# A change to a kernel

A Trainium2 kernel in raw Bass. Each change is traced through the code before it is run; then its result is given, and at the end why.

## The inputs

From the reference program:

~~~python
D_MODEL = 1024
BATCH = 1
SEQ = 256
DEPTH = 2
CHUNK = 64
N_MIXERS = 2
N_ATTN_LAYERS = (DEPTH + 1) // 2
N_REC_LAYERS = DEPTH // 2
N_HEADS = 16
HEAD_DIM = D_MODEL // N_HEADS
LEFT_CHUNKS = 8
BAND_CHUNKS = LEFT_CHUNKS + 1
BAND = BAND_CHUNKS * CHUNK
MAX_REL_DIST = 128
N_REL = 2 * MAX_REL_DIST + 1
NEG_INF = -1e30
D_RNN = D_MODEL
N_RG_BLOCKS = 8
RG_BLOCK = D_RNN // N_RG_BLOCKS
CONV_WIDTH = 4
RG_C = 8.0
D_FF = 4 * D_MODEL
RMS_EPS = 1e-6
DEPTH_2 = 1
N_MEM = 256
EPS = 1e-6
GLA_HEADS = 4
GLA_DK = D_MODEL // (2 * GLA_HEADS)
GLA_DV = D_MODEL // GLA_HEADS
GLA_RANK = 16
GLA_GATE_NORM = 16.0
GLA_CHUNK = 64
DSA_HEADS = 8
DSA_KV_HEADS = 2
DSA_HD = D_MODEL // DSA_HEADS
IDX_HEADS = 8
IDX_DIM = 64
TOPK_MAX = 256
Q_BLOCK = 128
REL_BUCKETS = 32
REL_MAX_DIST = 128
X_HEADS = 4
X_HD = D_MODEL // X_HEADS
N_BRANCH = 3
W_IN_COLS = 11352
_drawn_inputs = setup_inputs
def setup_inputs(seed=0):
    out = dict(first_inputs(seed))
    for name, value in second_inputs(seed + 1).items():
        if name != "x":
            out[name + "_2"] = value
    return out
def setup_inputs(seed=0):
    import zlib
    import numpy as np
    out = dict(_drawn_inputs(seed))
    spreads = {}
    factors = {'rec_b_ga': 21.372,
     'rec_b_gx': 5.686,
     'g_mem_2': 8.0,
     'b_gla_a_2': 8.0,
     'g_gla_2': 8.0,
     'rel_bias_2': 6.223}
    for name, (base, spread) in spreads.items():
        noise = np.random.default_rng([zlib.crc32(name.encode()), seed]).standard_normal(out[name].shape)
        drawn = base * np.exp(spread * noise) if base else spread * noise
        out[name] = __import__('jax').numpy.asarray(drawn.astype(out[name].dtype))
    for name, factor in factors.items():
        out[name] = (out[name] * factor).astype(out[name].dtype)
    return out
~~~

## The kernel

This version passes the check below. Parts that the changes do not touch are left out, as marked.

~~~python
from contextlib import ExitStack
from math import log
import numpy as np
import concourse.bass as bass
from concourse import mybir
P = 128
S = 256
D = 1024
NC = D // P
F32 = mybir.dt.float32
F32R = mybir.dt.float32r
ALU = mybir.AluOpType
ACT = mybir.ActivationFunctionType
AX = mybir.AxisListType.X
RAW, HIS = 5, 3
PITCH = 383
TILE = 2048
NEG = -1e30
GONE = -3e38
TAKEN = -3.4e38
VEC = [("norm_mix", 16), ("norm_mlp", 16), ("norm_final", 8), ("rec_b_in", 16), ("rec_conv_w", 32),
       ("rec_conv_b", 8), ("rec_b_ga", 8), ("rec_b_gx", 8), ("rec_a_param", 8), ("rec_b_o", 8),
       ("g_pre_2", 8), ("g_post_2", 8), ("g_mem_2", 8), ("b_gla_a_2", 4), ("g_gla_2", 2)]
VCOL = {}
for _name, _n in VEC:
    VCOL[_name] = sum(n for _, n in VEC[:len(VCOL)])
NV = sum(n for _, n in VEC)
def mlp_plan(n):
    out = [(f"w1_{n}", 0)]
    for i in range(1, 16):
        out += [(f"w1_{n}", i), (f"w2_{n}", i - 1)]
    return out + [(f"w2_{n}", 15)]
def plan():
    out = [("wv", i) for i in range(4)] + [("wk", 0), ("wq", 0)]
    for i in range(1, 4):
        out += [("wk", i), ("wq", i)]
# ... lines 37 to 51 left out
PLAN = plan()
class Count:
    def __init__(self, sem):
        self.sem, self.n = sem, 0
def build(nc, A, out):
    ctx = ExitStack()
    PE, ACTE, DVE, POOL, SP = nc.tensor, nc.scalar, nc.vector, nc.gpsimd, nc.sync
    def sem(name):
        return Count(ctx.enter_context(nc.semaphore(name)))
# ... lines 61 to 63 left out
    c_in = sem("inputs")
    c_tab, c_tab2, c_toep, c_toep2, c_out = sem("tab"), sem("tab2"), sem("toep"), sem("toep2"), sem("out")
    c_gw, c_late, c_mem, c_one, c_vec = sem("gatew"), sem("late"), sem("mem"), sem("one"), sem("vec")
    c_x0, c_x1, c_x2, c_x3 = sem("x0"), sem("x1"), sem("x2"), sem("x3")
    waited = {}
    def wait(eng, *toks):
        for tok in toks:
            if tok is None:
                continue
            c, n = tok
            if waited.get((id(eng), id(c)), 0) < n:
                waited[(id(eng), id(c))] = n
                eng.wait_ge(c.sem, n)
    def inc(ins, c, k=1):
        c.n += k
        ins.then_inc(c.sem, k)
        return (c, c.n)
    def act(o, i, f, after=(), **k):
        wait(ACTE, *after)
        return inc(ACTE.activation(o, i, f, **k), c_act)
    def dve(op, *a, after=(), **k):
        wait(DVE, *after)
        return inc(op(*a, **k), c_dve)
    def pool(op, *a, after=(), **k):
        wait(POOL, *after)
        return inc(op(*a, **k), c_pool)
    def last_pe(ins):
        return inc(ins, c_pe)
    base = (nc.sbuf_base + 63) // 64 * 64
    top = [base]
    def region(n):
        at = top[0]
        top[0] += n
        assert top[0] <= nc.sbuf_usable_end, top[0]
        return at
    def place(name, off, free, dt=F32):
        return nc.alloc_sbuf_tensor_at(name, [P] + list(free), dt, offset=off)
    o_raw = region(RAW * 4 * TILE)
    o_hi = region(HIS * 4 * TILE)
    o_slot = [region(8192) for _ in range(15)]
    raw = [place(f"raw_{i}", o_raw + i * 8192, [TILE]) for i in range(RAW)]
    lo = [place(f"lo_{i}", o_raw + i * 8192, [TILE], F32R) for i in range(RAW)]
    hi = [place(f"hi_{i}", o_hi + i * 8192, [TILE], F32R) for i in range(HIS)]
    def slot(name, i, free=(NC, S), dt=F32, off=0):
        return place(name, o_slot[i] + off, free, dt)
    def small(name, free, dt=F32):
        n = 4
        for f in free:
            n *= f
        return place(name, region((n + 31) // 32 * 32), free, dt)
    vec = small("vec", [NV])
    ones = small("ones", [P])
    ident = small("ident", [P])
    gmask = small("gmask", [P])
    reset = small("reset", [S])
    sq = [small(f"sq{i}", [S]) for i in range(4)]
    rms_t = small("rms_t", [S])
    rstd = small("rstd", [S])
    L = [small(f"L{i}", [512]) for i in range(2)]
    PT = [small(f"PT{i}", [512]) for i in range(2)]
    stat = small("stat", [16, 8])
    o_tmp = region(5 * 1024)
    tmp = [place(f"tmp{i}", o_tmp + 1024 * i, [S]) for i in range(5)]
    epsc = small("epsc", [1])
    dec = small("dec", [4, 4])
    bank = [ctx.enter_context(nc.psum_tensor(f"bank{i}", [P, 512], F32)) for i in range(8)]
    def gain(name, j):
        return vec[:, VCOL[name] + j:VCOL[name] + j + 1]
    issued, cut, used = [0], [0], [0]
    hi_tok, lo_tok, raw_tok, w_tok = {}, {}, {}, {}
    def issue_dma(u):
        name, i = PLAN[u]
        if u >= RAW:
            wait(SP, w_tok[u - RAW])
        raw_tok[u] = inc(SP.dma_start(raw[u % RAW][:, :], A[name][i]), c_raw[u % RAW], 16)
    def cut_hi(u):
        if u >= HIS:
            wait(ACTE, w_tok[u - HIS])
        wait(ACTE, raw_tok[u])
        hi_tok[u] = inc(ACTE.activation(hi[u % HIS][:, :], raw[u % RAW][:, :], ACT.Copy), c_hi)
    def cut_lo(u):
        r, h, l = raw[u % RAW], hi[u % HIS], lo[u % RAW]
        wait(DVE, hi_tok[u])
        lo_tok[u] = inc(DVE.tensor_tensor(l[:, :], r[:, :], h[:, :].bitcast(F32), ALU.subtract), c_lo)
    def advance():
        t = used[0]
        while issued[0] < min(t + RAW, len(PLAN)):
            issue_dma(issued[0])
            issued[0] += 1
        while cut[0] <= min(t, len(PLAN) - 1):
            cut_hi(cut[0])
            cut[0] += 1
        while len(lo_tok) < cut[0]:
            cut_lo(len(lo_tok))
        while cut[0] < min(t + HIS, len(PLAN)):
            cut_hi(cut[0])
            cut[0] += 1
    def take(name, i, run=True):
        t = used[0]
        assert PLAN[t] == (name, i), (PLAN[t], name, i)
        if run:
            advance()
        while len(lo_tok) <= t:
            cut_lo(len(lo_tok))
        wait(PE, lo_tok[t])
        return hi[t % HIS], lo[t % RAW]
    def ahead(n):
        while cut[0] < n:
            cut_hi(cut[0])
            cut[0] += 1
        while len(lo_tok) < n:
            cut_lo(len(lo_tok))
    def flush():
        while len(lo_tok) < cut[0]:
            cut_lo(len(lo_tok))
    def give(ins):
        w_tok[used[0]] = inc(ins, c_w)
        used[0] += 1
        return w_tok[used[0] - 1]
    def mm3(o, ah, al, bh, bl, start, stop, skip=False):
        PE.matmul(o, ah, bh, start=start, stop=False, skip_group_check=skip)
        PE.matmul(o, ah, bl, start=False, stop=False, skip_group_check=skip)
        return PE.matmul(o, al, bh, start=False, stop=stop, skip_group_check=skip)
    free = [None] * 8
    def block(tile, x, j, b, by_tokens, k):
        wh, wl = tile
        xh, xl = x
        o = bank[b][:, 0:S]
        if by_tokens:
            r = slice(j * P, (j + 1) * P)
            return mm3(o, xh[:, k, r], xl[:, k, r], wh[:, k * 256:(k + 1) * 256], wl[:, k * 256:(k + 1) * 256],
                       k == 0, k == NC - 1)
        c = k * 256 + j * 128
        return mm3(o, wh[:, c:c + P], wl[:, c:c + P], xh[:, k, :], xl[:, k, :], k == 0, k == NC - 1)
    def halves(name, i, x, banks, by_tokens):
        tile = []
        def half(j):
            if j == 0:
                tile.append(take(name, i, False))
            wait(PE, free[banks[j]])
            for k in range(NC):
                m = block(tile[0], x, j, banks[j], by_tokens, k)
            return last_pe(m) if j == 0 else give(m)
        return half
    def both(name, i, x, banks, evac, by_tokens, ready):
        tile = take(name, i)
        t = [None, None]
        if ready is None:
            for j in range(2):
                b = banks[j]
                wait(PE, free[b])
                for k in range(NC):
                    m = block(tile, x, j, b, by_tokens, k)
                t = last_pe(m) if j == 0 else give(m)
                free[b] = evac(j, bank[b][:, 0:S], t)
        else:
            wait(PE, free[banks[0]], free[banks[1]])
            for k in range(NC):
                wait(PE, ready[k])
                for j in range(2):
                    m = block(tile, x, j, banks[j], by_tokens, k)
                    if j == 0 and k == NC - 1:
                        t0 = last_pe(m)
            t1 = give(m)
            free[banks[0]] = evac(0, bank[banks[0]][:, 0:S], t0)
            free[banks[1]] = evac(1, bank[banks[1]][:, 0:S], t1)
    def cols(name, i, x, banks, evac, ready=None):
        both(name, i, x, banks, lambda j, ps, t: evac(2 * i + j, ps, t), False, ready)
    def toks(name, i, x, banks, evac, ready=None):
        both(name, i, x, banks, lambda j, ps, t: evac(i, j, ps, t), True, ready)
    def rows(name, i, n, xh, xl, part=None, done=None):
        wh, wl = take(name, i, part != 1)
        done = done or []
        for j in range(NC) if part is None else range(4 * part, 4 * part + 4):
            b = j // 2
            if i == 0:
                wait(PE, free[b])
            for k in range(2):
                c = k * 1024 + j * 128
                m = mm3(bank[b][:, (j % 2) * S:(j % 2 + 1) * S], wh[:, c:c + P], wl[:, c:c + P], xh[:, k, :], xl[:, k, :],
                        i == 0 and k == 0 and j % 2 == 0, i == n - 1 and k == 1, skip=True)
            if i == n - 1 and j % 2:
                done.append(last_pe(m) if j < NC - 1 else give(m))
        if i < n - 1 and part != 0:
            give(m)
        return done
    def in_steps(name, i, x, banks, evac, by_tokens=False):
        half = halves(name, i, x, banks, by_tokens)
        def step(j):
            if j == 0:
                advance()
            t = half(j)
            b = banks[j]
            ps = bank[b][:, 0:S]
            free[b] = evac(i, j, ps, t) if by_tokens else evac(2 * i + j, ps, t)
        return [lambda: step(0), lambda: step(1)]
    def load(dst, src):
        return inc(SP.dma_start(dst, src), c_in, 16)
    h = slot("h", 0)
    t_eps = dve(DVE.memset, epsc[:, :], 1e-6)
# ... lines 264 to 266 left out
    t_vec = inc(SP.dma_start(vec[:, :], A["vec"]), c_vec, 16)
    issue_dma(0)
    issued[0] = 1
    load(ident[:, :], A["ident"])
    relT = slot("relT", 14, [2, 16])
    selA = slot("selA", 14, [2, 384], off=256)
    selB = slot("selB", 14, [384], off=3584)
    relB = slot("relB", 14, [8], off=5120)
    load(relT[:, :, :], A["relT"])
    load(selA[:, :, :], A["selA"])
    load(selB[0:32, :], A["selB"])
    load(relB[0:32, :], A["rel_bias_2"])
    load(gmask[:, :], A["gmask"])
    t_in = load(reset[:, :], A["reset"])
    mem = slot("mem", 6)
    mh, ml = slot("mh", 12, dt=F32R), slot("ml", 13, dt=F32R)
    issue_dma(1)
    issued[0] = 2
    t_mem = inc(SP.dma_start(mem[:, :, :], A["memT"]), c_mem, 16)
    while issued[0] < RAW - 1:
        issue_dma(issued[0])
        issued[0] += 1
    sq_read = [None] * 4
    def logs():
        ACTE.preload_act_table_set("natural_log_exp_and_others")
    def mean_square(src, add=None, ready=None, after=(), hooks=()):
        acc, t_src, ts = sq[3], [], []
        t_acc = None
        for j in range(NC):
            t = ready[j] if ready else None
            if add is not None:
                done, bias = add
                i1 = bank[j // 2][:, (j % 2) * S:(j % 2 + 1) * S]
                if bias is None:
                    t = dve(DVE.tensor_tensor, src[:, j, :], i1, src[:, j, :], ALU.add, after=[done[j // 2]])
                else:
                    t = dve(DVE.scalar_tensor_tensor, out=src[:, j, :], in0=i1, scalar=gain(bias, j),
                            in1=src[:, j, :], op0=ALU.add, op1=ALU.add, after=[done[j // 2]])
                free[j // 2] = t
            t_src.append(t)
            if j == 0:
                t_acc = act(acc[:, :], src[:, j, :], ACT.Square, after=[t, sq_read[3], *after])
                continue
            t = act(sq[j % 3][:, :], src[:, j, :], ACT.Square, after=[t, sq_read[j % 3], *after])
            if j < 6:
                t_acc = pool(POOL.tensor_tensor, acc[:, :], acc[:, :], sq[j % 3][:, :], ALU.add, after=[t, t_acc])
                sq_read[j % 3] = t_acc
            else:
                ts.append(t)
        if hooks:
            hooks[0]()
        wait(PE, t_acc, free[6])
        sq_read[3] = last_pe(PE.matmul(bank[6][:, 0:S], ones[:, :], acc[:, :], start=True, stop=False))
        for j in (6, 7):
            wait(PE, ts[j - 6])
            t_ms = last_pe(PE.matmul(bank[6][:, 0:S], ones[:, :], sq[j % 3][:, :], start=False, stop=j == NC - 1))
            sq_read[j % 3] = t_ms
        if hooks:
            hooks[1]()
        t = act(rms_t[:, :], bank[6][:, 0:S], ACT.Ln, scale=1.0 / D, bias=epsc[:, 0:1], after=[t_ms, t_eps])
        free[6] = t
        t_r = act(rstd[:, :], rms_t[:, :], ACT.Exp, scale=-0.5, after=[t])
        return t_r, t_src
    def gained(src, name, g0, dst, t_src, after=()):
        return [dve(DVE.tensor_scalar, dst[:, j, :], src[:, j, :], gain(name, g0 + j), None, ALU.mult,
                    after=[t_src[j], *after]) for j in range(NC)]
    GROUPS = [(0, 1), (1, 2), (2, 4), (4, 6), (6, 8)]
    def spread(hg, t_g, x, t_r, after=(), mid=None):
        xh, xl = x
        ready, t_m = {}, {}
        def product(g):
            a, b = GROUPS[g]
            t_m[g] = dve(DVE.tensor_tensor, hg[:, a:b, :], hg[:, a:b, :], rstd[:, :].unsqueeze(1).to_broadcast([P, b - a, S]),
                         ALU.mult, after=[t_r, *t_g[a:b]])
        product(0)
        for g, (a, b) in enumerate(GROUPS):
            t = act(xh[:, a:b, :], hg[:, a:b, :], ACT.Copy, after=[t_m[g], *after])
            if g + 1 < len(GROUPS):
                product(g + 1)
            t = dve(DVE.tensor_tensor, xl[:, a:b, :], hg[:, a:b, :], xh[:, a:b, :].bitcast(F32), ALU.subtract, after=[t])
            for j in range(a, b):
                ready[j] = t
            if g == 2 and mid:
                mid()
        return ready
    def norm(src, name, g0, x, hg, add=None, ready=None, fill=None, after=(), hooks=(), preload=True, mid=None):
        if fill:
            half, banks, evac = fill
            f0 = half(0)
        if preload:
            logs()
        t_g = []
        if not hooks:
            flush()
        if ready and src is not hg and hooks:
            t_g = gained(src, name, g0, hg, [ready[j] for j in range(NC)], after)
        t_r, t_src = mean_square(src, add, ready, after, hooks)
        if fill:
            f1 = half(1)
        t_g = t_g or gained(src, name, g0, hg, t_src, after)
        out = spread(hg, t_g, x, t_r, after, mid)
        if fill:
            free[banks[0]] = evac(0, bank[banks[0]][:, 0:S], f0)
            free[banks[1]] = evac(1, bank[banks[1]][:, 0:S], f1)
        return out
    x = (slot("xh", 1, dt=F32R), slot("xl", 2, dt=F32R))
    hg = slot("hg", 2)
    wait(PE, t_one)
    wait(DVE, t_vec)
    tab_dram = A["scratch"]
    def tables():
        wait(PE, t_in)
        PE.matmul(bank[7][0:16, 0:384], relT[:, 0, :], selA[:, 0, :], start=True, stop=False)
        PE.matmul(bank[7][0:16, 0:384], relT[:, 1, :], selA[:, 1, :], start=False, stop=True)
        return last_pe(PE.matmul(bank[5][0:8, 0:384], relB[0:32, :], selB[0:32, :], start=True, stop=True))
    t_tm = []
    ready = norm(h, "norm_mix", 0, x, hg, ready=[t_h[j // 2] for j in range(NC)],
                 hooks=[lambda: None, lambda: (t_tm.append(tables()), ahead(1))], mid=lambda: ahead(2))
    def softmax_tail(Lb, tiles, mx, t_max, src_neg, st):
        t = t_max
        for n, (a, b) in enumerate(tiles):
            t = act(Lb[:, a:b], Lb[:, a:b], ACT.Exp, scale=-1.0, bias=st[:, n:n + 1], accum_out=st[:, 2 + n:3 + n],
                    after=[t_max])
        t = dve(DVE.reciprocal, st[:, 4:6], st[:, 2:4], after=[t])
        for n, (a, b) in enumerate(tiles):
            t2 = dve(DVE.tensor_scalar, Lb[:, a:b], Lb[:, a:b], st[:, 4 + n:5 + n], None, ALU.mult, after=[t])
        return t2
    TT = [(0, 256), (256, 384)]
    head_n = [0]
    L_free, PT_free = [None, None], [None, None]
    def scores(qT, kT, sb_):
        wait(PE, free[sb_])
        PE.matmul(bank[sb_][:, 0:256], qT[:, P:S], kT, start=True, stop=True)
        return last_pe(PE.matmul(bank[sb_][:, 256:384], qT[:, 0:P], kT[:, 0:P], start=True, stop=True, skip_group_check=True))
    def soft(t_s, sb_, bias, mask, t_b):
        n = head_n[0]
        head_n[0] += 1
        Lb, st = L[n % 2], stat[:, n % 16, :]
        if mask is None:
            for a, (o, e, c) in enumerate([(0, 256, 0), (256, 384, 128)]):
                t = dve(DVE.tensor_tensor_reduce, out=Lb[:, o:e], in0=bank[sb_][:, o:e], in1=bias[:, c:256], scale=-1.0,
                        scalar=3.4e38, op0=ALU.add, op1=ALU.min, accum_out=st[:, a:a + 1], after=[t_s, t_b, L_free[n % 2]])
            free[sb_] = t
        else:
            for a, (o, e, c) in enumerate([(0, 256, 0), (256, 384, 128)]):
                t = dve(DVE.tensor_tensor, Lb[:, o:e], bank[sb_][:, o:e], bias[:, c:256], ALU.add,
                        after=[t_s, t_b, L_free[n % 2]])
            free[sb_] = t
            for a, (o, e) in enumerate(TT):
                t = dve(DVE.tensor_tensor_reduce, out=Lb[:, o:e], in0=Lb[:, o:e], in1=mask[:, o:e], scale=-1.0,
                        scalar=3.4e38, op0=ALU.add, op1=ALU.min, accum_out=st[:, a:a + 1], after=[t])
        return n, softmax_tail(Lb, TT, None, t, None, st)
    def turn(n, t_p, pb, blocks, width):
        wait(PE, t_p, free[pb])
        for src, dst in blocks:
            m = PE.transpose(bank[pb][:, dst:dst + P], L[n % 2][:, src:src + P], ident[:, :])
        t = last_pe(m)
        L_free[n % 2] = t
        t2 = act(PT[n % 2][:, 0:width], bank[pb][:, 0:width], ACT.Copy, after=[t, PT_free[n % 2]])
        free[pb] = t2
        return t2
    CAUSAL = [(256, 0), (0, 128), (128, 256)]
    def weigh(n, t_t, o, V, lo_, hi_):
        wait(PE, t_t)
        PE.matmul(o, V[:, 0, lo_:hi_], PT[n % 2][:, 0:256], start=True, stop=False)
        t = last_pe(PE.matmul(o[:, P:S], V[:, 1, lo_:hi_], PT[n % 2][:, 256:384], start=False, stop=True))
        PT_free[n % 2] = t
        return t
    q, k = slot("q", 5), slot("k", 6)
    v = slot("v", 7, [2, D])
    oh, ol = slot("oh", 10, dt=F32R), slot("ol", 11, dt=F32R)
    def to_v(i, j, ps, t):
        return dve(DVE.tensor_copy, v[:, j, i * 256:(i + 1) * 256], ps, after=[t])
    def to_k(n, ps, t):
        return act(k[:, n, :], ps, ACT.Copy, after=[t])
    q_tok = {}
    def to_q(n, ps, t):
        q_tok[n] = act(q[:, n, :], ps, ACT.Copy, scale=0.125, after=[t])
        return q_tok[n]
    tabA = slot("tabA", 5, [384])
    tabB = slot("tabB", 5, [384], off=2048)
    t1 = dve(DVE.tensor_copy, tabA[0:16, :], bank[7][0:16, 0:384], after=t_tm)
    t2 = dve(DVE.tensor_copy, tabB[0:8, :], bank[5][0:8, 0:384], after=t_tm)
    free[7], free[5] = t1, t2
    t_tab = []
    for n0, n, tab, c in ((0, 16, tabA, c_tab), (16, 8, tabB, c_tab2)):
        wait(POOL, t2)
        t_tab.append(inc(POOL.dma_start(bass.AP(tab_dram.tensor, n0 * P * PITCH, [[P * PITCH, n], [PITCH, P], [1, PITCH]]),
                                        tab[0:n, 0:PITCH].unsqueeze(1).to_broadcast([n, P, PITCH])), c, 16))
    def toeplitz(dst, row, n, c, t):
        wait(POOL, t)
        return inc(POOL.dma_start(dst, bass.AP(tab_dram.tensor, row * P * PITCH + 127, [[PITCH - 1, P], [P * PITCH, n], [1, 256]])),
                   c, 16)
    toks("wv", 0, x, (4, 5), to_v, ready)
    T = place("T", o_slot[8], [16, 256])
    t = toeplitz(T[:, :, :], 0, 16, c_toep, t_tab[0])
    mg = place("mg", o_slot[13], [NC, S])
    m_ready = norm(mem, "g_mem_2", 0, (mh, ml), mg, ready=[t_mem] * NC, preload=False,
                   hooks=[lambda: toks("wv", 1, x, (4, 5), to_v), lambda: toks("wv", 2, x, (4, 5), to_v)])
    wait(POOL, t)
    t_T = inc(POOL.memset(T[0:64, :, 192:256], NEG), c_pool)
    toks("wv", 3, x, (4, 5), to_v)
    cols("wk", 0, x, (4, 5), to_k)
    cols("wq", 0, x, (4, 5), to_q)
    wait(PE, free[4], free[5], (c_dve, c_dve.n))
    def pipeline(n_heads, start, middle, end, fills):
        st1, st2 = {}, {}
        for i in range(n_heads + 2):
            if i in fills:
                fills[i]()
            if i < n_heads:
                st1[i] = start(i)
            if 1 <= i <= n_heads:
                st2[i - 1] = middle(i - 1, st1[i - 1])
            if 2 <= i:
                end(i - 2, st2[i - 2])
    o_tok = {}
    def a_start(i):
        j, r = i // 2, (i % 2) * 64
        wait(PE, q_tok[j])
        t = scores(q[r:r + 64, j, :], k[r:r + 64, j, :], 4)
        return soft(t, 4, T[:, i, :], None, t_T)
    def a_middle(i, s):
        return s[0], turn(s[0], s[1], 5, CAUSAL, 384)
    def a_end(i, s):
        r = (i % 2) * 64
        if i % 2 == 0:
            wait(PE, free[7])
        t = weigh(s[0], s[1], bank[7][r:r + 64, 0:S], v, i * 64, i * 64 + 64)
        if i % 2:
            j = i // 2
            t1 = act(oh[:, j, :], bank[7][:, 0:S], ACT.Copy, after=[t])
            o_tok[j] = dve(DVE.tensor_tensor, ol[:, j, :], bank[7][:, 0:S], oh[:, j, :].bitcast(F32), ALU.subtract, after=[t1])
            free[7] = o_tok[j]
    def wo_part(i, part=None, done=None):
        wait(PE, o_tok[2 * i], o_tok[2 * i + 1])
        return rows("wo", i, 4, oh[:, 2 * i:2 * i + 2, :], ol[:, 2 * i:2 * i + 2, :], part, done)
    steps = []
    for i in range(1, 4):
        steps += in_steps("wk", i, x, (6, 3), to_k) + in_steps("wq", i, x, (6, 3), to_q)
    for i in range(3):
        steps += [lambda i=i: wo_part(i, 0), lambda i=i: wo_part(i, 1)]
    pipeline(16, a_start, a_middle, a_end, dict(enumerate(steps)))
    done = wo_part(3)
    mk, mv = slot("mk", 3), slot("mv", 4, [2, D])
    mk_tok, mv_tok = {}, {}
    wait(PE, m_ready[7])
    def mem_fill(name, i, banks=(7, 0)):
        def evac(j, ps, t):
            if name == "mk":
                mk_tok[i] = act(mk[:, 2 * i + j, :], ps, ACT.Copy, after=[t])
                return mk_tok[i]
            mv_tok[i] = act(mv[:, j, i * 256:(i + 1) * 256], ps, ACT.Copy, after=[t])
            return mv_tok[i]
        return halves(name, i, (mh, ml), banks, name == "mv"), banks, evac
    zf = [slot(f"zf{i}", 5, [S], off=1024 * i) for i in range(4)]
    zr = [slot(f"zr{i}", 6, [S], off=1024 * i) for i in range(4)]
    zh = [slot(f"zh{i}", 7, [2, S], F32R, off=2048 * i) for i in range(3)]
    zl = [slot(f"zl{i}", 10, [2, S], F32R, off=2048 * i) for i in range(3)]
    def mlp(layer, done, bias, fill):
        ready = norm(h, "norm_mlp", 8 * layer, x, hg, add=(done, bias), fill=fill)
        z_tok, z_free = {}, {}
        def to_z(n, ps, t):
            i, j = n // 2, n % 2
            t1 = act(zr[n % 4][:, :], ps, ACT.Relu, after=[t, z_tok.get(i - 2)])
            t2 = act(zh[i % 3][:, j, :], zr[n % 4][:, :], ACT.Square, after=[t1, z_free.get(i - 3)])
            t3 = dve(DVE.tensor_tensor, zf[n % 4][:, :], zr[n % 4][:, :], zr[n % 4][:, :], ALU.mult, after=[t1])
            z_tok[i] = dve(DVE.tensor_tensor, zl[i % 3][:, j, :], zf[n % 4][:, :], zh[i % 3][:, j, :].bitcast(F32),
                           ALU.subtract, after=[t2, t3, z_free.get(i - 3)])
            return t1
        def down(i):
            wait(PE, z_tok[i])
            d = rows(f"w2_{layer}", i, 16, zh[i % 3], zl[i % 3])
            z_free[i] = w_tok[used[0] - 1]
            return d
        for i in range(17):
            if i < 16:
                cols(f"w1_{layer}", i, x, (4, 5), to_z, ready if i == 0 else None)
            if i > 0:
                d = down(i - 1)
        return d
    done = mlp(0, done, None, mem_fill("mk", 0))
    ready = norm(h, "norm_mix", 8, x, hg, add=(done, None), fill=mem_fill("mk", 1))
    XW = S + 3
    xbr = place("xbr", o_slot[5], [NC, XW])
    xc, rg, ig, tt, yb = slot("xc", 7), slot("rg", 8), slot("ig", 9), slot("tt", 10), slot("yb", 11)
    gw = slot("gw", 14, [2, NC, P])
    wait(ACTE, ready[0])
    t_gw = inc(ACTE.dma_start(gw[:, :, :, :], A["gatew"]), c_gw, 16)
    gh, gl = slot("gh", 5, dt=F32R), slot("gl", 8, dt=F32R)
# ... lines 557 to 559 left out
    t = act(z8[:, 0:8], ap_, ACT.Abs)
    t1 = dve(DVE.tensor_scalar, z8[:, 8:16], ap_, -1.0, 0.0, ALU.mult, ALU.max)
    t = act(z8[:, 16:24], z8[:, 0:8], ACT.Exp, scale=-1.0, after=[t])
    t = act(z8[:, 24:32], z8[:, 16:24], ACT.Ln, bias=1.0, after=[t])
    t = dve(DVE.tensor_tensor, z8[:, 32:40], z8[:, 8:16], z8[:, 24:32], ALU.add, after=[t, t1])
    t = dve(DVE.tensor_scalar, sp_[:, 0:8], z8[:, 32:40], 8.0, None, ALU.mult, after=[t])
    t_sp = dve(DVE.tensor_scalar, sp_[:, 8:16], z8[:, 32:40], -8.0, None, ALU.mult)
# ... lines 567 to 570 left out
    def to_y(n, ps, t):
        return act(yb[:, n - 8, :], ps, ACT.Gelu_apprx_tanh, bias=gain("rec_b_in", n), after=[t])
    def to_x(n, ps, t):
        t1 = act(xbr[:, n, 3:XW], ps, ACT.Identity, bias=gain("rec_b_in", n), after=[t])
        t = dve(DVE.tensor_scalar, xc[:, n, :], xbr[:, n, 0:S], gain("rec_conv_w", n), gain("rec_conv_b", n),
                ALU.mult, ALU.add, after=[t1, t_pad])
        for w in range(1, 4):
            t = dve(DVE.scalar_tensor_tensor, out=xc[:, n, :], in0=xbr[:, n, w:w + S], scalar=gain("rec_conv_w", 8 * w + n),
                    in1=xc[:, n, :], op0=ALU.mult, op1=ALU.add, after=[t])
        xc_tok[n] = t
        return t1
    def gates(n):
        wait(PE, xc_tok[n], t_gw)
        for m, (dst, name, b) in enumerate([(rg, "rec_b_ga", 6), (ig, "rec_b_gx", 7)]):
            wait(PE, free[b])
            t = last_pe(PE.matmul(bank[b][:, 0:S], gw[:, m, n, :], xc[:, n, :], start=True, stop=True))
            free[b] = act(dst[:, n, :], bank[b][:, 0:S], ACT.Sigmoid, bias=gain(name, n), after=[t])
            g_tok[n, m] = free[b]
        t_t[n] = act(tt[:, n, :], rg[:, n, :], ACT.Tanh, scale=sp_[:, n:n + 1], after=[t_sp, g_tok[n, 0]])
        t_gi[n] = pool(POOL.tensor_tensor, ig[:, n, :], ig[:, n, :], xc[:, n, :], ALU.mult, after=[g_tok[n, 1], xc_tok[n]])
    def decays(n0):
        for n in range(n0, n0 + 4):
            t_a[n] = act(rg[:, n, :], rg[:, n, :], ACT.Exp, scale=sp_[:, 8 + n:9 + n], after=[t_t[n]])
            s = tmp[n % 3]
            t = dve(DVE.tensor_tensor, s[:, :], rg[:, n, :], rg[:, n, :], ALU.mult, after=[t_a[n]])
            t_m[n] = dve(DVE.scalar_tensor_tensor, out=tt[:, n, :], in0=s[:, :], scalar=1.0, in1=tt[:, n, :], op0=ALU.add,
                         op1=ALU.mult, after=[t])
        for n in range(n0, n0 + 4, 2):
            t_s[n] = t_s[n + 1] = act(tt[:, n:n + 2, :], tt[:, n:n + 2, :], ACT.Sqrt, after=[t_m[n + 1]])
    def recur(n):
        t = dve(DVE.tensor_tensor, ig[:, n, :], tt[:, n, :], ig[:, n, :], ALU.mult, after=[t_s[n], t_gi[n]])
        t = dve(DVE.tensor_tensor_scan, tt[:, n, :], rg[:, n, :], ig[:, n, :], 0.0, ALU.mult, ALU.add, after=[t])
        t = dve(DVE.tensor_tensor, tt[:, n, :], tt[:, n, :], yb[:, n, :], ALU.mult, after=[t, t_y])
        t1 = act(gh[:, n, :], tt[:, n, :], ACT.Copy, after=[t])
        gh_tok[n] = dve(DVE.tensor_tensor, gl[:, n, :], tt[:, n, :], gh[:, n, :].bitcast(F32), ALU.subtract, after=[t1])
    for i in range(4, 8):
        cols("rin", i, x, (4, 5), to_y, ready if i == 4 else None)
    t_y = free[5]
    for i in range(4):
# ... lines 610 to 613 left out
        if i == 3:
            decays(0)
    fill, banks, evac = mem_fill("mk", 2, (0, 1))
    f0 = fill(0)
    gates(6)
    gates(7)
    f1 = fill(1)
    for n in range(4):
        recur(n)
    decays(4)
    free[0] = evac(0, bank[0][:, 0:S], f0)
    free[1] = evac(1, bank[1][:, 0:S], f1)
# ... lines 626 to 633 left out
    logs()
    t_r, t_src = mean_square(h, (done, None))
    t_g = gained(h, "norm_final", 0, hg, t_src)
    f1 = half(1)
    t_res = {}
    for a, b in GROUPS:
        t = dve(DVE.tensor_tensor, h[:, a:b, :], hg[:, a:b, :], rstd[:, :].unsqueeze(1).to_broadcast([P, b - a, S]), ALU.mult,
                after=[t_r, *t_g[a:b]])
        for j in range(a, b):
            t_res[j] = t
    free[b0] = evac(0, bank[b0][:, 0:S], f0)
    free[b1] = evac(1, bank[b1][:, 0:S], f1)
    ready = norm(h, "g_pre_2", 0, x, hg, ready=t_res, fill=mem_fill("mv", 1))
    merged = slot("merged", 5)
    ik, low = slot("ik", 5, [S]), slot("low", 5, [S], off=1024)
    sc, wk_, cm = [slot(f"sc{n}", 5, [384], off=2048 + 1536 * n) for n in range(3)]
    rl = [slot(f"rl{n}", 10, [384], off=1536 * n) for n in range(2)]
    iw, mx8 = slot("iw", 10, [2, 32], off=3072), slot("mx8", 10, [2, 8], off=3328)
    up = slot("up", 10, [512], off=4096)
    dq = slot("dq", 6)
    iq = slot("iq", 7, [4, S])
    dk = slot("dk", 7, [2, S], off=4096)
    dv = slot("dv", 7, [2, S], off=6144)
    sz = slot("sz", 8)
    T2 = slot("T2", 9, [8, 256])
    yh, yl = slot("yh", 10, dt=F32R), slot("yl", 11, dt=F32R)
    gq, gk = slot("gq", 12, [4, S]), slot("gk", 12, [4, S], off=4096)
    gv = slot("gv", 13, [2, D])
    gb, kd = slot("gb", 14, [4, S]), slot("kd", 14, [4, S], off=4096)
    wait(ACTE, ready[0])
    t_late = inc(ACTE.dma_start(cm[:, :], A["cm"]), c_late, 16)
    t_late = inc(ACTE.dma_start(up[0:16, :], A["w_gla_a_up_2"][0]), c_late, 16)
    tok = {}
    def keep(name, dst, scale=1.0, base=0):
        def evac(n, ps, t):
            tok[name, n] = act(dst[:, n - base, :], ps, ACT.Copy, scale=scale, after=[t])
            return tok[name, n]
        return evac
    def keep_tokens(name, dst):
        def evac(i, j, ps, t):
            tok[name, i, j] = act(dst[:, j, i * 256:(i + 1) * 256], ps, ACT.Copy, after=[t])
            return tok[name, i, j]
        return evac
    def to_misc(n, ps, t):
        tok["misc", n] = act((ik, low)[n][:, :], ps, ACT.Copy, after=[t])
        return tok["misc", n]
    cols("misc", 0, x, (4, 5), to_misc, ready)
    t_T2 = toeplitz(T2[:, :, :], 16, 8, c_toep2, t_tab[1])
    for i in range(2):
        cols("iq", i, x, (4, 5), keep("iq", iq))
    wait(PE, tok["misc", 1], free[6])
    for j in range(2):
        m = PE.transpose(bank[6][:, 32 * j:32 * j + 32], low[0:32, j * P:(j + 1) * P], ident[0:32, 0:32])
    t = last_pe(m)
    t_iw = dve(DVE.tensor_scalar, iw[:, :, :].rearrange("p a b -> p (a b)"), bank[6][:, 0:64], 8 ** -0.5, 64 ** -0.5,
               ALU.mult, ALU.mult, after=[t])
    free[6] = t_iw
    score = {"t": None}
    rl_free = [None, None]
    def index_head(i):
        r = (i % 2) * 64
        b = 6 + i % 2
        wait(PE, tok["iq", i // 2], tok["misc", 0], free[b])
        PE.matmul(bank[b][:, 0:256], iq[r:r + 64, i // 2, P:S], ik[r:r + 64, :], start=True, stop=True)
        t = last_pe(PE.matmul(bank[b][:, 256:384], iq[r:r + 64, i // 2, 0:P], ik[r:r + 64, 0:P], start=True, stop=True,
                              skip_group_check=True))
        t = act(rl[i % 2][:, :], bank[b][:, 0:384], ACT.Relu, after=[t, rl_free[i % 2]])
        free[b] = t
        ts = []
        for j, (a, e) in ((1, TT[0]), (0, TT[1])):
            w = iw[:, j, 16 + i:17 + i]
            if i == 0:
                ts.append(dve(DVE.tensor_scalar, sc[:, a:e], rl[0][:, a:e], w, None, ALU.mult, after=[t, t_iw]))
            else:
                ts.append(dve(DVE.scalar_tensor_tensor, out=sc[:, a:e], in0=rl[i % 2][:, a:e], scalar=w, in1=sc[:, a:e],
                              op0=ALU.mult, op1=ALU.add, after=[t, score["t"]]))
        score["t"] = rl_free[i % 2] = ts[-1]
    def top8(r):
        t = score["t"]
        src = sc if r == 0 else wk_
        ts = [dve(DVE.max, mx8[:, j, :], src[:, a:e], after=[t]) for j, (a, e) in enumerate(TT)]
        for j, (a, e) in enumerate(TT):
            t = dve(DVE.match_replace, wk_[:, a:e], mx8[:, j, :], src[:, a:e], TAKEN, after=[ts[j]])
        score["t"] = t
    for i in range(4):
        index_head(i)
    cols("dk", 0, x, (4, 5), keep("dk", dk))
    for i in range(4, 8):
        index_head(i)
    score["t"] = dve(DVE.tensor_tensor, sc[:, :], sc[:, :], cm[:, :], ALU.add, after=[score["t"], t_late])
    toks("dv", 0, x, (4, 5), keep_tokens("dv", dv))
    top8(0)
    for i in range(4):
        cols("dq", i, x, (4, 5), keep("dq", dq, scale=128 ** -0.5))
        top8(1 + i)
    for i in (2, 3):
        m2 = mem_fill("mv", i)
        toks("mv", i, (mh, ml), (4, 5), lambda i_, j, ps, t: m2[2](j, ps, t))
        top8(3 + i)
    for i in range(2):
# ... lines 734 to 737 left out
    t = dve(DVE.tensor_scalar, sc[:, :], wk_[:, :], -3.2e38, NEG, ALU.is_gt, ALU.mult, after=[score["t"]])
    t_mask = dve(DVE.tensor_tensor, sc[:, :], sc[:, :], cm[:, :], ALU.min, after=[t])
    for i in range(2):
        cols("gk", i, x, (4, 5), keep("gk", gk))
    wait(PE, t_late)
    g_t, e_t = {}, {}
    def decay_sum(n):
        b = 6 + n % 2
        u, w = tmp[n % 2], tmp[2 + n % 2]
        wait(PE, free[b])
        t = last_pe(PE.matmul(bank[b][:, 0:S], up[0:16, n * P:(n + 1) * P], low[0:16, :], start=True, stop=True))
        t = act(u[:, :], bank[b][:, 0:S], ACT.Identity, bias=gain("b_gla_a_2", n), after=[t, g_t.get(n - 2)])
        free[b] = t
        t = act(w[:, :], u[:, :], ACT.Abs, after=[t])
        t = act(w[:, :], w[:, :], ACT.Exp, scale=-1.0, after=[t])
        t = act(w[:, :], w[:, :], ACT.Ln, bias=1.0, after=[t])
        t = dve(DVE.scalar_tensor_tensor, out=u[:, :], in0=u[:, :], scalar=0.0, in1=w[:, :], op0=ALU.min, op1=ALU.subtract,
                after=[t])
        g_t[n] = dve(DVE.tensor_tensor_scan, gb[:, n, :], reset[:, :], u[:, :], 0.0, ALU.mult, ALU.add, after=[t])
    def decayed(n):
        ep, en = tmp[n % 2], tmp[2 + n % 2]
        t = act(ep[:, :], gb[:, n, :], ACT.Exp, scale=1.0 / 16, after=[g_t[n], g_t[3], e_t.get(n - 2)])
        t1 = act(en[:, :], gb[:, n, :], ACT.Exp, scale=-1.0 / 16)
        t2 = dve(DVE.tensor_copy, dec[:, n, :], ep[:, 63:S:64], after=[t])
        dve(DVE.scalar_tensor_tensor, out=gq[:, n, :], in0=gq[:, n, :], scalar=128 ** -0.5, in1=ep[:, :], op0=ALU.mult,
            op1=ALU.mult, after=[tok["gq", n]])
        t = dve(DVE.tensor_tensor, kd[:, n, :], gk[:, n, :], en[:, :], ALU.mult, after=[t1, tok["gk", n]])
        e_t[n] = dve(DVE.tensor_tensor, gk[:, n, :].rearrange("p (c t) -> p c t", c=4),
                     kd[:, n, :].rearrange("p (c t) -> p c t", c=4), dec[:, n, :].unsqueeze(2).to_broadcast([P, 4, 64]),
                     ALU.mult, after=[t, t2])
    logs()
    for i in range(4):
        toks("gv", i, x, (4, 5), keep_tokens("gv", gv))
        decay_sum(i)
    def to_sz(name):
        def evac(n, ps, t):
            tok[name, n] = act(sz[:, n, :], ps, ACT.Silu, after=[t, tok.get(("sz free", n))])
            return tok[name, n]
        return evac
# ... lines 777 to 781 left out
    def d_start(i):
        wait(PE, tok["dq", i], tok["dk", i // 4])
        return soft(scores(dq[:, i, :], dk[:, i // 4, :], 4), 4, T2[:, i, :], mask, t_T2)
    y = {}
    def d_end(i, s):
        wait(PE, free[7])
        c = (i // 4) * 128
        t = weigh(s[0], s[1], bank[7][:, 0:S], dv, c, c + 128)
        o = tmp[i % 2]
        t = dve(DVE.tensor_tensor, o[:, :], bank[7][:, 0:S], sz[:, i, :], ALU.mult, after=[t, tok["dz", i], y.get(("d", i - 2))])
        free[7] = tok["sz free", i] = t
        t1 = act(yh[:, i, :], o[:, :], ACT.Copy, after=[t])
        y["d", i] = dve(DVE.tensor_tensor, yl[:, i, :], o[:, :], yh[:, i, :].bitcast(F32), ALU.subtract, after=[t1])
    wait(DVE, t_mask)
    wait(PE, tok["dv", 0, 0], tok["dv", 0, 1])
    logs()
    pipeline(8, d_start, a_middle, d_end,
             {2 * i + 2: lambda i=i: cols("xq", i, x, (6, 3), keep("xq", xq, scale=1.0 / 16)) for i in range(4)})
    for i in range(4):
        cols("gz", i, x, (4, 5), to_sz("gz"))
    og = slot("og", 7)
    at = [slot(f"at{i}", 9, [2, P], off=1024 * i) for i in range(2)]
    ktT = [slot(f"ktT{i}", 9, [2, P], off=2048 + 1024 * i) for i in range(2)]
    st = [slot(f"st{i}", 9, [256], off=4096 + 1024 * i) for i in range(3)]
    gms = slot("gms", 14, [4, S])
    gdone, g_head, ms_t = {}, {}, {}
    def g_first(n):
        A_, K_ = at[n % 2], ktT[n % 2]
        wait(PE, e_t[n], free[0])
        for j in range(2):
            m = PE.matmul(bank[0][:, j * P:(j + 1) * P], kd[:, n, j * P:(j + 1) * P], gq[:, n, j * P:(j + 1) * P],
                          start=True, stop=True, skip_group_check=True)
        t = last_pe(m)
        t_at = dve(DVE.tensor_tensor, A_[:, :, :], bank[0][:, 0:S].rearrange("p (a b) -> p a b", a=2),
                   gmask[:, :].unsqueeze(1).to_broadcast([P, 2, P]), ALU.mult, after=[t, gdone.get(n - 2)])
        free[0] = t_at
        wait(PE, free[1])
        for j in range(2):
            m = PE.transpose(bank[1][:, j * P:(j + 1) * P], gk[:, n, j * P:(j + 1) * P], ident[:, :])
        t = last_pe(m)
        t_k = act(K_[:, :, :], bank[1][:, 0:S].rearrange("p (a b) -> p a b", a=2), ACT.Copy, after=[t, gdone.get(n - 2)])
        free[1] = t_k
        g_head[n] = (t_at, t_k)
    def g_states(n):
        K_ = ktT[n % 2]
# ... lines 827 to 835 left out
        free[3] = t
        t = dve(DVE.scalar_tensor_tensor, out=st[2][:, :], in0=st[1][:, :], scalar=dec[:, n, 2:3], in1=bank[2][:, 256:512],
                op0=ALU.mult, op1=ALU.add, after=[t])
        free[2] = t
        g_head[n] += (t,)
    def g_second(n):
        A_ = at[n % 2]
# ... lines 843 to 861 left out
    def g_third(n, t):
        wait(PE, t, free[2])
        sq_read[2] = last_pe(PE.matmul(bank[2][:, 0:S], ones[:, :], sq[2][:, :], start=True, stop=True))
        free[2] = ms_t[n] = act(gms[:, n, :], bank[2][:, 0:S], ACT.Copy, after=[sq_read[2]])
    m_tok = {}
    def to_g(n, ps, t):
        tok["g", n] = act(tmp[3 + n % 2][:, :], ps, ACT.Sigmoid, after=[t, m_tok.get(n - 2), m_tok.get(n + 6)])
        return tok["g", n]
    def to_m(first):
        def evac(n, ps, t):
            if first:
                m_tok[n] = dve(DVE.tensor_tensor, merged[:, n, :], ps, tmp[3 + n % 2][:, :], ALU.mult, after=[t, tok["g", n]])
                return m_tok[n]
            t = dve(DVE.tensor_tensor, tmp[n % 2][:, :], ps, tmp[3 + n % 2][:, :], ALU.mult, after=[t, tok["g", n], m_tok.get(n - 2)])
            m_tok[n] = dve(DVE.tensor_tensor, merged[:, n, :], merged[:, n, :], tmp[n % 2][:, :], ALU.add, after=[t])
            return t
        return evac
    Y = (yh, yl)
# ... lines 880 to 893 left out
    def g_out(i):
        w = tmp[i % 2]
        t = dve(DVE.scalar_tensor_tensor, out=w[:, :], in0=og[:, i, :], scalar=gain("g_gla_2", i % 2), in1=gms[:, i // 2, :],
                op0=ALU.mult, op1=ALU.mult, after=[t_gr, y.get(("g", i - 2))])
        t = dve(DVE.tensor_tensor, w[:, :], w[:, :], sz[:, i, :], ALU.mult, after=[t, tok["gz", i]])
        t1 = act(yh[:, i, :], w[:, :], ACT.Copy, after=[t, dsa_done])
        y["g", i] = dve(DVE.tensor_tensor, yl[:, i, :], w[:, :], yh[:, i, :].bitcast(F32), ALU.subtract,
                        after=[t1, dsa_done])
# ... lines 902 to 912 left out
        free[4] = t
        t = dve(DVE.tensor_reduce, s_[:, 0:2], Lb[:, :].rearrange("p (a b) -> p a b", a=2), AX, ALU.min, after=[t])
        return n, softmax_tail(Lb, [(0, 256), (256, 512)], None, t, None, s_)
    def x_middle(i, s):
        return s[0], turn(s[0], s[1], 5, [(256, 0), (0, 128), (384, 256), (128, 384)], 512)
# ... lines 918 to 930 left out
    def to_zx(n, ps, t):
        tok["zx", n] = dve(DVE.tensor_copy, zx[:, n, :], ps, after=[t])
        return tok["zx", n]
# ... lines 934 to 937 left out
    def x_out(a):
        b = a + 2
        t = dve(DVE.tensor_tensor, ox[:, a:b, :], ox[:, a:b, :], zx[:, a:b, :], ALU.mult, after=[t_zx, y["x", 7]])
        t1 = act(xh2[:, a:b, :], ox[:, a:b, :], ACT.Copy, after=[t])
        y["x2"] = dve(DVE.tensor_tensor, xl2[:, a:b, :], ox[:, a:b, :], xh2[:, a:b, :].bitcast(F32), ALU.subtract,
                      after=[t1, y["g", 7]])
# ... lines 944 to 951 left out
    def last_in(n):
        t1 = act(fh[:, n, :], merged[:, n, :], ACT.Copy, after=[m_tok[n]])
        f_tok[n] = dve(DVE.tensor_tensor, fl[:, n, :], merged[:, n, :], fh[:, n, :].bitcast(F32), ALU.subtract, after=[t1])
    def last_rows(i):
        wait(PE, f_tok[2 * i + 1])
        return rows("wf", i, 4, fh[:, 2 * i:2 * i + 2, :], fl[:, 2 * i:2 * i + 2, :])
# ... lines 958 to 970 left out
    t_r, _ = mean_square(res, ready=t_cp)
    outT = out.rearrange("(j p) s -> p j s", p=P)
    t_g = gained(res, "g_post_2", 0, res, t_cp, after=[t_r])
# ... lines 974 to 983 left out
def bucket(d):
    if d < 16:
        return d
    return min(31, 16 + int(log(d / 16) / log(8) * 16))
def constants():
    f = np.float32
    selA = np.zeros((P, 2, 384), f)
    selB = np.zeros((32, 384), f)
# ... lines 992 to 999 left out
    return {
        "selA": selA, "selB": selB, "ones": np.ones((P, P), f), "ident": np.eye(P, dtype=f),
        "gmask": ((s <= t) & (s // 64 == t // 64)).astype(f),
        "reset": np.tile((np.arange(S) % 64 != 0).astype(f), (P, 1)),
        "cm": np.where(key > query, f(GONE), f(0)).astype(f),
    }
def by_cols(w):
    return np.ascontiguousarray(w.reshape(NC, P, -1, 256).transpose(2, 1, 0, 3)).reshape(-1, P, TILE)
def by_rows(w):
    return np.ascontiguousarray(w.reshape(-1, 2, P, D).transpose(0, 2, 1, 3)).reshape(-1, P, TILE)
def feature(x):
    return np.ascontiguousarray(x.T.reshape(NC, P, S).transpose(1, 0, 2))
def kernel(**inputs):
# ... lines 1013 to 1035 left out
    A = {n: nc.dram_tensor(f"in_{n}", v.shape, F32, kind="ExternalInput").ap() for n, v in arrays.items()}
    A["scratch"] = nc.dram_tensor("scratch", (24, P, PITCH), F32).ap()
    out = nc.dram_tensor("out_0", (D, S), F32, kind="ExternalOutput").ap()
# ... lines 1039 to 1042 left out
~~~

## The check

Each version is built for the chip and then run in the instruction-level simulator with its race detector on. The run must end, and the outputs must be finite and agree with the reference within bounds. A version can fail by a data race, a semaphore race, a deadlock, NaN or inf, wrong values, a read of memory that it has not written, or a refusal by the build. The simulator fills memory that was never written with NaN and refuses most reads of bytes that still belong to an earlier tile.

## Change 1, to the kernel above

~~~diff
--- before.py
+++ after.py
@@ -155,9 +155,7 @@
             cut[0] += 1
         while len(lo_tok) < cut[0]:
             cut_lo(len(lo_tok))
-        while cut[0] < min(t + HIS, len(PLAN)):
-            cut_hi(cut[0])
-            cut[0] += 1
+        more()
     def take(name, i, run=True):
         t = used[0]
         assert PLAN[t] == (name, i), (PLAN[t], name, i)
@@ -176,6 +174,13 @@
     def flush():
         while len(lo_tok) < cut[0]:
             cut_lo(len(lo_tok))
+    def more():
+        while cut[0] < min(used[0] + HIS, len(PLAN)):
+            while issued[0] <= cut[0]:
+                issue_dma(issued[0])
+                issued[0] += 1
+            cut_hi(cut[0])
+            cut[0] += 1
     def give(ins):
         w_tok[used[0]] = inc(ins, c_w)
         used[0] += 1
@@ -323,6 +328,8 @@
             sq_read[j % 3] = t_ms
         if hooks:
             hooks[1]()
+        else:
+            more()
         t = act(rms_t[:, :], bank[6][:, 0:S], ACT.Ln, scale=1.0 / D, bias=epsc[:, 0:1], after=[t_ms, t_eps])
         free[6] = t
         t_r = act(rstd[:, :], rms_t[:, :], ACT.Exp, scale=-0.5, after=[t])
@@ -331,7 +338,7 @@
         return [dve(DVE.tensor_scalar, dst[:, j, :], src[:, j, :], gain(name, g0 + j), None, ALU.mult,
                     after=[t_src[j], *after]) for j in range(NC)]
     GROUPS = [(0, 1), (1, 2), (2, 4), (4, 6), (6, 8)]
-    def spread(hg, t_g, x, t_r, after=(), mid=None):
+    def spread(hg, t_g, x, t_r, after=()):
         xh, xl = x
         ready, t_m = {}, {}
         def product(g):
@@ -346,10 +353,8 @@
             t = dve(DVE.tensor_tensor, xl[:, a:b, :], hg[:, a:b, :], xh[:, a:b, :].bitcast(F32), ALU.subtract, after=[t])
             for j in range(a, b):
                 ready[j] = t
-            if g == 2 and mid:
-                mid()
         return ready
-    def norm(src, name, g0, x, hg, add=None, ready=None, fill=None, after=(), hooks=(), preload=True, mid=None):
+    def norm(src, name, g0, x, hg, add=None, ready=None, fill=None, after=(), hooks=(), preload=True):
         if fill:
             half, banks, evac = fill
             f0 = half(0)
@@ -364,10 +369,12 @@
         if fill:
             f1 = half(1)
         t_g = t_g or gained(src, name, g0, hg, t_src, after)
-        out = spread(hg, t_g, x, t_r, after, mid)
+        out = spread(hg, t_g, x, t_r, after)
+        flush()
         if fill:
             free[banks[0]] = evac(0, bank[banks[0]][:, 0:S], f0)
             free[banks[1]] = evac(1, bank[banks[1]][:, 0:S], f1)
+            more()
         return out
     x = (slot("xh", 1, dt=F32R), slot("xl", 2, dt=F32R))
     hg = slot("hg", 2)
@@ -378,10 +385,11 @@
         wait(PE, t_in)
         PE.matmul(bank[7][0:16, 0:384], relT[:, 0, :], selA[:, 0, :], start=True, stop=False)
         PE.matmul(bank[7][0:16, 0:384], relT[:, 1, :], selA[:, 1, :], start=False, stop=True)
-        return last_pe(PE.matmul(bank[5][0:8, 0:384], relB[0:32, :], selB[0:32, :], start=True, stop=True))
+        return last_pe(PE.matmul(bank[3][0:8, 0:384], relB[0:32, :], selB[0:32, :], start=True, stop=True))
     t_tm = []
     ready = norm(h, "norm_mix", 0, x, hg, ready=[t_h[j // 2] for j in range(NC)],
-                 hooks=[lambda: None, lambda: (t_tm.append(tables()), ahead(1))], mid=lambda: ahead(2))
+                 hooks=[lambda: None, lambda: (t_tm.append(tables()), ahead(1))])
+    ahead(2)
     def softmax_tail(Lb, tiles, mx, t_max, src_neg, st):
         t = t_max
         for n, (a, b) in enumerate(tiles):
@@ -446,8 +454,8 @@
     tabA = slot("tabA", 5, [384])
     tabB = slot("tabB", 5, [384], off=2048)
     t1 = dve(DVE.tensor_copy, tabA[0:16, :], bank[7][0:16, 0:384], after=t_tm)
-    t2 = dve(DVE.tensor_copy, tabB[0:8, :], bank[5][0:8, 0:384], after=t_tm)
-    free[7], free[5] = t1, t2
+    t2 = dve(DVE.tensor_copy, tabB[0:8, :], bank[3][0:8, 0:384], after=t_tm)
+    free[7], free[3] = t1, t2
     t_tab = []
     for n0, n, tab, c in ((0, 16, tabA, c_tab), (16, 8, tabB, c_tab2)):
         wait(POOL, t2)
@@ -459,11 +467,10 @@
                    c, 16)
     toks("wv", 0, x, (4, 5), to_v, ready)
     T = place("T", o_slot[8], [16, 256])
-    t = toeplitz(T[:, :, :], 0, 16, c_toep, t_tab[0])
     mg = place("mg", o_slot[13], [NC, S])
     m_ready = norm(mem, "g_mem_2", 0, (mh, ml), mg, ready=[t_mem] * NC, preload=False,
-                   hooks=[lambda: toks("wv", 1, x, (4, 5), to_v), lambda: toks("wv", 2, x, (4, 5), to_v)])
-    wait(POOL, t)
+                   hooks=[lambda: toks("wv", 1, x, (4, 5), to_v), lambda: (toks("wv", 2, x, (4, 5), to_v), flush())])
+    wait(POOL, toeplitz(T[:, :, :], 0, 16, c_toep, t_tab[0]))
     t_T = inc(POOL.memset(T[0:64, :, 192:256], NEG), c_pool)
     toks("wv", 3, x, (4, 5), to_v)
     cols("wk", 0, x, (4, 5), to_k)
~~~

### Trace

1. The hunks, in order.
 - `advance`: its last loop becomes `more()`. It touches hi/raw rings, `c_hi` and `c_raw`.
 - New `more()`: issues DMAs on SP if needed, then cuts hi up to `used[0] + HIS`.
 - `mean_square`: without hooks, `more()` runs before the Ln.
 - `spread` and `norm`: `mid` is dropped. `norm` adds `flush()` after `spread`, and `more()` after a fill's evacuation.
 - `tables`: the relB product moves from bank 5 to bank 3.
 - First norm: `ahead(2)` moves from `mid` to after the norm.
 - Table copies: tabB is read from bank 3, and `free[3]` replaces `free[5]`.
 - `toeplitz(T…)`: the issue moves from before the memory norm to after it. The second hook gains `flush()`. It touches T (slots 8, 9), the scratch DRAM, `c_tab`, `c_toep` and the POOL queue.

2. Ring arithmetic of `more()`. Can `cut_hi(u)` ask for a token that does not exist? The bound gives u ≤ used+2, so `w_tok[u - HIS]` has index ≤ used-1, which `give` has already set. `issue_dma(u)` asks for `w_tok[u-5]`, index ≤ used-3, also set. After an ordinary `advance` at t0, cut is t0+3 and issued t0+5. Around norm_final and g_pre_2, two fills pass without `advance`. Used goes to t0+1, t0+2, t0+3, and cut to t0+4, t0+5, t0+6. At u=t0+5, issued is t0+5, so the inner loop issues that DMA into raw[t0 % 5] after `w_tok[t0]`. Tile t0's readers are finished by then, because its lo cut follows its hi cut and its matmuls follow both.

3. Is hi overwritten while a fill still reads it? In `norm`, `half(0)` of tile `used` reads hi[used % 3], while `more()` in `mean_square` writes hi[(used+2) % 3] after `w_tok[used-1]`. These are different buffers. After `half(1)` gives the tile, the later `more()` writes hi[(used+2) % 3] for the new `used`, which is the fill tile's own buffer, and waits on that fill's `w_tok`. That closes it.

4. Can ACT and DVE lock? `mean_square` places the Copy before Ln on ACT. It waits on a raw DMA and an earlier PE give. Inside `norm` the matching `cut_lo` sits in `flush()` after `spread`, and every ACT operation of `spread` needs only DVE products placed before that flush; norm_final's `cut_lo` sits in the `flush()` that opens the next `norm`. In the memory norm, after wv 2, used=3, cut=5 and four lo tokens exist, so the hook's `flush()` runs `cut_lo(4)`. It needs `hi_tok[4]`, whose Copy waits `w_tok[1]` (wv 1) and raw 4, issued by `advance` at t=0. No cycle follows. Copy is filler in every activation set, by the Trainium skill's page "ScalarE: Activation LUTs", so the added Copies need no table switch.

5. First norm without `mid`. `ahead(1)` has cut tile 0, the new `flush()` finds nothing left, and `ahead(2)` cuts tile 1 from raw 1, whose DMA was issued earlier. `toks("wv", 0, …)` then takes tile 0 with its lo token present.

6. Bank 3 for the relB product. Who else touches bank 3 before the copy? The first norm uses bank 6, wv uses 4 and 5, and tabA's product uses 7. The product is [8, 384] fp32, 1536 bytes, inside a bank. The copy waits `t_tm`. The next writer is `in_steps("wk", 1, x, (6, 3), …)`, and `halves` has `wait(PE, free[banks[j]])` with `free[3] = t2`. Bank 5 no longer has this reader, so its empty `free[5]` at wv 0 is harmless.

7. The moved `toeplitz` carries a wait: `wait(POOL, t)` with t = `t_tab[0]`, the completion of the DMA that reads tabA. Before the change POOL met it ahead of the memory norm's additions. Now POOL issues the two table DMAs, runs the five additions of `mean_square(mem)`, and only then waits. What had depended on the early position?
 - tabA is `slot("tabA", 5, [384])`: slot 5, bytes 0–1535, partitions 0–15.
 - `q = slot("q", 5)` has bytes n·1024 to n·1024+1023 for `q[:, n, :]`. `cols("wq", 0, …, to_q)` therefore writes bytes 0–2047 for n=0 and 1, over tabA.
 So an ACT write must follow the end of the table DMA's read.

8. The old chain. POOL waited `c_tab` ≥ 16, then did the additions; the last gave `t_acc`. PE had `wait(PE, t_acc, free[6])` before the ones product. The wq 0 matmuls come later on PE, and `to_q` waits on their token. The DMA's read was thus finished before q was written.

9. The new chain, searched from `to_q` backwards. `to_q(0)` waits only on the wq 0 PE token. PE waited on lo tokens (DVE, ACT, raw DMAs), `ready` (DVE), `free[4]`/`free[5]` (DVE, ACT), `free[6]` and the last two squares of `mean_square` (ACT), `t_one` and `t_in` (input DMAs), and `t_acc`. The `t_acc` increment now comes from additions placed after the DMA's issue but before any wait on it. Issue is not completion: the Trainium skill's page "DMA: Bandwidth & Descriptors" says the completion semaphore is the ordering available.
 Does another wait on `c_tab` intervene? Only `toeplitz` takes `t_tab[0]`. After it, `t_T` (`c_pool`) is first awaited in `soft`, on DVE inside `pipeline`, which follows `cols("wq", 0, …)`. ACT's own `c_pool` waits are on `sq_read`, set by additions, all earlier than the POOL wait. The trailing `wait(PE, free[4], free[5], (c_dve, c_dve.n))` also stands after `to_q` and names no `c_tab`. Nothing orders the two accesses.

10. Size of the exposure. That DMA writes 16·128·383·4 bytes, about 3.1 MB, in 1532-byte rows, each reading tabA again; wv 0–3 and wk 0 run meanwhile. It might end in time in a given run, but the missing order holds on every schedule, and the check has a race detector.

11. Other parts of the move. T's 16384 bytes in slots 8 and 9 are still written by the DMA, then by the memset after its wait, then read after `t_T`. The toeplitz read of scratch still waits for `t_tab[0]`. tabB, bytes 2048–3583, meets q[:, 2] only in pipeline fill 2, after `a_middle(0)`; its own wait is not moved by this diff. The slot 6 reuse by k is unchanged.

12. Weighing. Rings, banks and queue order close. The one fault is the lost order between the `c_tab` DMA reading tabA and ACT writing `q[:, 0, :]` and `q[:, 1, :]` in slot 5. The forecast is that the race detector reports a data race there before any value is compared.

Verdict before the run: it fails with a data race (chance of passing: 8 in 100).

### Result

The version failed with a data race.

~~~text
RaceCondition: Single-core race (core 0)
WRITE(q_217) without proper synchronization with prior op READ(tabA_222) that updates tab to 16, but this WRITE only waited on tab >= 0. The prior op is SDMA packets on SWDGE queue 0 (qPoolDynamic) engines 0,1,2,3,4,5,6,7,8,9,10,11,12,13,14,15 (#0 on engine 0).
Prior Instruction I-228 :  PL DMACopy wait:S[dve]>=21 out=[dt.float32@scratch_set:[[383, 2048], [1, 1], [1, 383]]] in=[dt.float32@tabA_222_set:[[384, 16], [0, 128], [1, 383]]] queue=qPoolDynamic mode=Copy oob_is_err=True cce_op=AluOpType.bypass single_packet=False ant_dge_precooked=False  update:S[tab]+=16
Current Instruction I-660 : ACT Activation wait:S[pe]>=13 out=[dt.float32@q_217_set:[[2048, 128], [1, 256]]] in=[dt.float32@bank4_set:[[512, 128], [1, 256]], 0, 0.125, 0] func=ActivationFunctionType.Copy  update:S[act]++1
~~~

## Trying a fix

Steps 7 to 9 found this fault. I-228 is the table DMA reading `tabA_222` and adding 16 to `tab`; I-660 is the ACT Copy of `to_q` into `q_217`, with `wait:S[pe]>=13`. `tab >= 0` is the missing wait on `t_tab[0]`, supplied here at the writer.

~~~diff
--- before.py
+++ after.py
@@ -450,5 +450,5 @@
     q_tok = {}
     def to_q(n, ps, t):
-        q_tok[n] = act(q[:, n, :], ps, ACT.Copy, scale=0.125, after=[t])
+        q_tok[n] = act(q[:, n, :], ps, ACT.Copy, scale=0.125, after=[t, t_tab[0]])
         return q_tok[n]
     tabA = slot("tabA", 5, [384])
~~~

ACT now waits for `tab` at 16 before its first q write, so the read of tabA has ended; later q writes follow on ACT. The awaited DMA needs only DVE copies, so no cycle arises, and `c_tab` has one increment. tabB stays ordered: T's later DMA on the same rings completes before `t_T`, and `soft(0)` awaits that before `q[:, 2, :]`. A second fault in the prefetching of `more()` is the remaining risk. Chance of passing: 88 in 100.

The patched version passed the check.

The run confirms that the write and the DMA's read are now ordered; the patched version was not run on a chip. The patch cures the fault at the writer and keeps the moved `toeplitz`. It gives up any overlap of ACT's work from the first q copy on with the tabA DMA. tabB needs no mend: its order rests on the later T DMA in the same rings. No hunk of change 1 was tested alone.

## Why change 1 failed

The rule, in the message and the Trainium skill's page "DMA: Bandwidth & Descriptors", is that a DMA's completion semaphore gives the order. Before the change, POOL's early wait, carried to PE by `t_acc`, protected slot 5. A chip has the same hole: a late DMA would copy q values into the table, though its timing there is not run.

The trace in hindsight. The forecast of the trace was right. Steps 7 to 9 decided it: the shared slot, the old path through `t_acc`, and the search back from `to_q`. Step 11 is incomplete where it says that tabB "meets q[:, 2] only in pipeline fill 2". Bytes 2048–3583 also cover 3072–3583 of `q[:, 3, :]`, written in fill 3. Both writes come after `t_T`, hence after T's DMA, whose completion follows tabB's read in the rings. The first result does not tell whether the DMA would have ended in time, which step 10 leaves open, since the detector asks for an order. The runs do not test steps 2 to 6 one by one; the patched version passed with those edits kept.

To carry over. When a DMA's issue and the wait in front of it are moved later on a queue, list which later writes into the earlier DMA's source bytes, and which later accesses to its destination, owed their order to that wait through work on the same queue, and trace each back to that semaphore. For a write into the source, the completion of a later DMA whose writes follow the read in every ring that the read uses serves as well, as for tabB.
